# A change to a kernel

A Trainium2 kernel in Tile. Each change is traced through the code before it is run; then its result is given, and at the end why.

## The inputs

From the reference program:

~~~python
D_MODEL = 2048
BATCH = 1
SEQ = 256
DEPTH = 1
D_CONV = 1024
CONV_K = 3
N_HEADS = 16
N_KV_HEADS = 4
HEAD_DIM = 64
D_ATTN = N_HEADS * HEAD_DIM
D_KV = N_KV_HEADS * HEAD_DIM
D_MIX = D_CONV + D_ATTN
D_IN = 3 * D_CONV + D_ATTN + 2 * D_KV
WINDOW = 128
ATTN_BLOCK = 128
N_GROUPS = 4
EXPERTS_PER_GROUP = 8
N_EXPERTS = N_GROUPS * EXPERTS_PER_GROUP
TOP_K = 2
D_EXPERT = 512
MOE_BLOCK = 256
PLE_DIM = 256
EPS = 1e-6
NEG_INF = -1e30
kernel_name = "hymba_conv_swa_hiermoe_ple"
_drawn_inputs = setup_inputs
def setup_inputs(seed: int = 0) -> dict:
    key = jax.random.key(seed)
    ks = jax.random.split(key, 24)
    f32 = jnp.float32
    def nrm(k, shape, scale):
        return jax.random.normal(k, shape, f32) * scale
    def gain(k, shape):
        return 1.0 + 0.02 * jax.random.normal(k, shape, f32)
    L = DEPTH
    return {
        "x": nrm(ks[0], (BATCH, SEQ, D_MODEL), 1.0),
        "p": nrm(ks[1], (DEPTH, BATCH, SEQ, PLE_DIM), 1.0),
        "norm_mix": gain(ks[2], (L, D_MODEL)),
        "w_in": nrm(ks[3], (L, D_MODEL, D_IN), D_MODEL ** -0.5),
        "conv_w": nrm(ks[4], (L, CONV_K, D_CONV), CONV_K ** -0.5),
        "q_norm": gain(ks[5], (L, HEAD_DIM)),
        "k_norm": gain(ks[6], (L, HEAD_DIM)),
        "sinks": nrm(ks[7], (L, N_HEADS), 0.5),
        "out_norm_conv": gain(ks[8], (L, D_CONV)),
        "out_norm_attn": gain(ks[9], (L, D_ATTN)),
        "w_out": nrm(ks[10], (L, D_MIX, D_MODEL), D_MIX ** -0.5),
        "norm_ffn": gain(ks[11], (L, D_MODEL)),
        "w_group": nrm(ks[12], (L, D_MODEL, N_GROUPS), D_MODEL ** -0.5),
        "b_group": nrm(ks[13], (L, N_GROUPS), 0.01),
        "w_router": nrm(ks[14], (L, D_MODEL, N_EXPERTS), D_MODEL ** -0.5),
        "b_router": nrm(ks[15], (L, N_EXPERTS), 0.01),
        "w_gate": nrm(ks[16], (L, N_EXPERTS, D_MODEL, D_EXPERT), D_MODEL ** -0.5),
        "w_up": nrm(ks[17], (L, N_EXPERTS, D_MODEL, D_EXPERT), D_MODEL ** -0.5),
        "w_down": nrm(ks[18], (L, N_EXPERTS, D_EXPERT, D_MODEL), D_EXPERT ** -0.5),
        "norm_ple": gain(ks[19], (L, D_MODEL)),
        "w_ple_gate": nrm(ks[20], (L, D_MODEL, D_MODEL), D_MODEL ** -0.5),
        "w_ple": nrm(ks[21], (L, PLE_DIM, D_MODEL), PLE_DIM ** -0.5),
    }
def setup_inputs(seed=0):
    import zlib
    import numpy as np
    out = dict(_drawn_inputs(seed))
    spreads = {}
    factors = {'q_norm': 8.535,
     'k_norm': 9.678,
     'out_norm_conv': 9.261,
     'b_group': 35.029,
     'b_router': 25.957,
     'norm_ple': 64.0,
     'sinks': 8.0,
     'out_norm_attn': 7.223,
     'norm_ffn': 4.246}
    for name, (base, spread) in spreads.items():
        noise = np.random.default_rng([zlib.crc32(name.encode()), seed]).standard_normal(out[name].shape)
        drawn = base * np.exp(spread * noise) if base else spread * noise
        out[name] = __import__('jax').numpy.asarray(drawn.astype(out[name].dtype))
    for name, factor in factors.items():
        out[name] = (out[name] * factor).astype(out[name].dtype)
    return out
~~~

## The kernel

This version passes the check below. Parts that the changes do not touch are left out, as marked.

~~~python
from contextlib import ExitStack
import concourse.bass as bass
import concourse.tile as tile
from concourse import mybir
from concourse._compat import with_exitstack
F32 = mybir.dt.float32
F32R = mybir.dt.float32r
BF16 = mybir.dt.bfloat16
I32 = mybir.dt.int32
AF = mybir.ActivationFunctionType
OP = mybir.AluOpType
AX = mybir.AxisListType
T, D = 256, 2048
DC, DA = 1024, 1024
NH, NKV, HD = 16, 4, 64
NE, NG, EPG, DE = 32, 4, 8, 512
EPS = 1e-6
BIG = 1e30
CAP = 32
NW = NE // 4
NSLOT = 23
NEG_D = -1e30
@with_exitstack
def kernel_body(ctx: ExitStack, tc: tile.TileContext, I, out):
# ... lines 25 to 30 left out
    C = ctx.enter_context(tc.tile_pool(name="const", bufs=1))
    W = ctx.enter_context(tc.tile_pool(name="work", bufs=2))
    R = ctx.enter_context(tc.tile_pool(name="ring", bufs=NSLOT))
    PS = ctx.enter_context(tc.tile_pool(name="ps", bufs=4, space=bass.MemoryType.PSUM))
    DR = ctx.enter_context(tc.tile_pool(name="dr", bufs=1, space=bass.MemoryType.DRAM))
    spill = DR.tile([2, 128, D], F32, name="spill")
    PA = ctx.enter_context(tc.tile_pool(name="pa", bufs=2, space=bass.MemoryType.PSUM))
    ctx.enter_context(tc.manual_schedule())
    used, KEEP = [0], [0]
    def reserve(n):
        KEEP[0] += n
    def alloc(shape, dt, name):
        used[0] += 1
        if name != "ld":
            KEEP[0] = max(KEEP[0] - 1, 0)
        assert used[0] <= NSLOT, (name, used, KEEP, nxt, loads[nxt[0]][0])
        return R.tile(shape, dt, name=name, tag="ring")
    loads, nxt, arrived = [], [0], {}
    def want(key, shape, src):
        loads.append((key, shape, src))
    def pump():
        while nxt[0] < len(loads) and used[0] < NSLOT - KEEP[0]:
            key, shape, src = loads[nxt[0]]
            t = alloc(shape, F32, "ld")
            for i, part in enumerate(src if isinstance(src, list) else [src]):
                nc.sync.dma_start(t[:, i] if isinstance(src, list) else t, part)
            arrived[key] = t
            nxt[0] += 1
    def free(n=1):
        used[0] -= n
        pump()
    def ps():
        return PS.tile([128, 512], F32, name="pst", tag="ps")
    def pa():
        return PA.tile([128, 2, 512], F32, name="pat", tag="pa")
    def w2(shape, name, dt=F32):
        return W.tile(shape, dt, name=name, tag="w2", bufs=6)
# ... lines 68 to 75 left out
    KORD = [2, 3, 0, 1]
# ... lines 77 to 79 left out
    def want_gu(w):
        for j4 in range(4):
            for nm, wt in (("g", w_gate), ("u", w_up)):
                for e in range(4 * w, 4 * w + 4):
                    want((nm, e, j4), [128, 4, 512],
                         wt[e].rearrange("(p j) f -> p j f", j=16)[:, 4 * j4:4 * j4 + 4, :])
    def want_d(w, c0, n):
        m = 512 // n
        for e in range(4 * w, 4 * w + 4, m):
            want(("d", e, c0), [128, m, 4, n],
                 [w_down[e + i].rearrange("(j p) n -> p j n", p=128)[:, :, c0:c0 + n] for i in range(m)])
    TC = [(0, 512), (512, 512), (1024, 512), (1536, 256), (1792, 256)]
# ... lines 92 to 98 left out
    def want_pg(c0, cn, n0):
        kn = cn // 128
        want(("pg", c0, n0), [128, kn, 2048 // kn],
             w_pg_v[:, c0 // 128:(c0 + cn) // 128, n0:n0 + 2048 // kn])
    for c0, cn in TC:
        kn = cn // 128
        for w in range(NW):
            if w == NW - 1 and (c0, cn) == TC[-1]:
                want_pg(c0, cn, 0)
            want_d(w, c0, cn)
        for n0 in range(0, D, 2048 // kn):
            if n0 or (c0, cn) != TC[-1]:
                want_pg(c0, cn, n0)
# ... lines 112 to 123 left out
    vec = C.tile([128, 128], F32, name="vec")
    vec1 = C.tile([16, 128], F32, name="vec1")
    nc.sync.dma_start(vec1, I["norm_mix"][0].rearrange("(k p) -> k p", p=128))
    pump()
    eps = C.tile([128, 1], F32, name="eps")
    nc.vector.memset(eps, EPS)
    one1 = C.tile([128, 1], F32, name="one1")
    nc.vector.memset(one1, 1.0)
    junk = C.tile([128, 1], F32, name="junk")
    nc.scalar.activation(junk, eps, AF.Sqrt)
    ij = C.tile([128, 128], F32, name="ij")
    nc.gpsimd.iota(ij, pattern=[[1, 128]], base=0, channel_multiplier=-1,
                   allow_small_or_imprecise_dtypes=True)
    ident = C.tile([128, 128], F32, name="ident")
    nc.vector.tensor_scalar(ident, ij, 0.0, None, op0=OP.is_equal)
    nc.gpsimd.dma_start(vec[88:89, 0:64], I["q_norm"])
    nc.gpsimd.dma_start(vec[88:89, 64:128], I["q_norm"])
# ... lines 141 to 147 left out
    sink = C.tile([128, NH], F32, name="sink")
    nc.gpsimd.dma_start(sink, rb(I["sinks"], NH))
    onesbd = C.tile([128, 128], F32, name="onesbd")
# ... lines 151 to 153 left out
    dist = C.tile([128, 384], F32, name="dist")
    nc.gpsimd.iota(dist[:, 0:128], pattern=[[1, 128]], base=0, channel_multiplier=-1,
                   allow_small_or_imprecise_dtypes=True)
    nc.gpsimd.iota(dist[:, 128:384], pattern=[[1, 256]], base=-128, channel_multiplier=-1,
                   allow_small_or_imprecise_dtypes=True)
    nc.gpsimd.affine_select(dist[:, 0:128], dist[:, 0:128], [[-1, 128]], OP.is_ge, NEG_D,
                            base=0, channel_multiplier=1)
# ... lines 161 to 164 left out
    slope = C.tile([128, 2, NH], F32, name="slope")
# ... lines 166 to 168 left out
    bias = C.tile([128, 36], F32, name="bias")
    nc.gpsimd.dma_start(bias[:, 0:NG], rb(I["b_group"], NG))
    nc.gpsimd.dma_start(bias[:, NG:36], rb(I["b_router"], NE))
    gffn = C.tile([128, 16], F32, name="gffn")
    nc.gpsimd.dma_start(gffn, I["norm_ffn"][0].rearrange("(p j) -> p j", j=16))
    wr = C.tile([128, 16, 36], F32, name="wr")
    nc.gpsimd.dma_start(wr[:, :, 0:NG], I["w_group"][0].rearrange("(k p) n -> p k n", p=128))
    nc.gpsimd.dma_start(wr[:, :, NG:36], I["w_router"][0].rearrange("(k p) n -> p k n", p=128))
    nsink = C.tile([128, NH], F32, name="nsink")
# ... lines 178 to 181 left out
    ss4 = C.tile([128, 2, 2], F32, name="ss4")
    rstd = C.tile([128, 4], F32, name="rstd")
# ... lines 184 to 188 left out
    nc.vector.tensor_add(rstd[:, 0:2], ss4[:, :, 0], ss4[:, :, 1])
    nc.scalar.activation(rstd[:, 2:4], rstd[:, 0:2], AF.Sqrt, bias=eps, scale=1.0 / D)
    nc.vector.reciprocal(rstd[:, 0:2], rstd[:, 2:4])
    def x_norm(h):
        hs = slice(512 * h, 512 * h + 512)
        nc.scalar.activation(xn[0][:, hs], xt[0][:, hs], AF.Copy, scale=rstd[:, 0:1])
        nc.vector.tensor_scalar(xn[1][:, hs], xt[1][:, hs], rstd[:, 1:2], None, op0=OP.mult)
    gmx = C.tile([128, 16], F32, name="gmx")
    vT = C.tile([128, 96], F32, name="vT")
# ... lines 198 to 201 left out
    gqk = C.tile([128, 1], F32, name="gqk")
    def vec_cols():
        pv = ps()
        nc.tensor.transpose(pv[:, 0:90], vec[0:90, :], ident[0:90, 0:90])
        nc.vector.tensor_copy(vT[:, 0:90], pv[:, 0:90])
        nc.vector.scalar_tensor_tensor(gqk, vT[:, 88:89], HD ** -0.5, vT[:, 89:90], op0=OP.mult, op1=OP.mult)
        nc.gpsimd.tensor_mul(wr, wr, g_ffn_k[:, :, None].to_broadcast([128, 16, 36]))
    def x_split(k2):
        pt = ps()
        for kk in range(2):
            k = 2 * k2 + kk
            for i in range(2):
                nc.tensor.transpose(pt[:, 256 * kk + 128 * i:256 * kk + 128 * i + 128],
                                    xn[i][:, 128 * k:128 * k + 128], ident)
        for kk in range(2):
            k = 2 * k2 + kk
            src = pt[:, 256 * kk:256 * kk + 256]
            xh, xl = xs[k // 4][:, k % 4, 0:256], xs[k // 4][:, k % 4, 256:512]
            nc.scalar.activation(xh, src, AF.Copy, scale=gmx[:, k:k + 1])
            nc.vector.scalar_tensor_tensor(xl, src, gmx[:, k:k + 1], xh.bitcast(F32),
                                           op0=OP.mult, op1=OP.subtract)
# ... lines 223 to 225 left out
    AHEAD = 3
    def split(i, src, shape):
        t = wsl[i % len(wsl)].rearrange("p (a s b) -> p a s b", a=shape[0], s=2)
        nc.scalar.copy(t[:, :, 0], src)
        nc.vector.tensor_sub(t[:, :, 1], src, t[:, :, 0].bitcast(F32))
        wsp[i] = t
    def prep(i):
        if i >= len(granules):
            return
        kind, a, b, q = granules[i]
        if kind == "in":
            split(i, arrived[a, b][:, 4 * q:4 * q + 4, :], [4, 256])
        else:
            split(i, arrived["wo", a, b][:, 2 * q:2 * q + 2, :], [2, 512])
        if q == 1:
            free()
    def keep_warm(n):
        for _ in range(n):
            nc.tensor.matmul(ps(), ident, wr.rearrange("p k n -> p (k n)")[:, 0:512], start=True, stop=True)
    bgq, deferred = [], []
    def defer(n, fn):
        deferred.append([n, fn])
    def run_deferred():
        for d in deferred:
            d[0] -= 1
        while deferred and deferred[0][0] <= 0:
            deferred.pop(0)[1]()
    def bg():
        while bgq:
            try:
                next(bgq[0])
                return
            except StopIteration:
                bgq.pop(0)
    def drain():
        while bgq:
            bg()
    def halves(pt, dst):
        lo = w2([128, 2, 256], "lo")
        nc.scalar.copy(lo, pt[:, :, 256:512])
        nc.vector.tensor_add(dst, pt[:, :, 0:256], lo)
    def k_norm():
# ... lines 268 to 270 left out
        vec_cols()
        pt = ps()
        nc.tensor.matmul(pt, onesbd, sq, start=True, stop=True)
        yield
        rs = w2([128, 2, 256], "rs")
        nc.scalar.activation(rs, pt.rearrange("p (a b) -> p a b", a=2), AF.Sqrt, bias=eps, scale=1.0 / HD)
        yield
        for b in range(2):
# ... lines 279 to 283 left out
    rq = C.tile([128, 2, NH], F32, name="rq")
    prq = [None]
    def q_sums(u):
# ... lines 287 to 290 left out
        if u == 0:
            prq[0] = ps()
        pv = prq[0][:, 0:32].rearrange("p (t h) -> p t h", t=2)
        for b in range(2):
            for tt in range(2):
                h = 4 * u + 2 * b
                nc.tensor.matmul(pv[:, tt, h:h + 2], sq[:, b, 128 * tt:128 * tt + 128], onesbd[:, 0:128:64],
                                 start=True, stop=True)
        yield
        if u == 3:
            nc.scalar.activation(rq, pv, AF.Sqrt, bias=eps, scale=1.0 / HD)
            nc.vector.reciprocal(rq, rq)
            nc.vector.tensor_mul(rq, rq, slope[:, 1, None, :].to_broadcast([128, 2, NH]))
    def attention():
# ... lines 305 to 309 left out
        def scores(b):
            kb, kh = b // 4, (b // 2) % 2
            sp[b] = [ps(), ps()]
            for s in range(2):
                rows = slice(64 * s, 64 * s + 64)
                kk = (kT if kh == s else kS)[rows, kb, :]
                nc.tensor.matmul(sp[b][s][:, 0:128], qT[rows, b, 0:128], kk[:, 0:128], start=True, stop=True)
                nc.tensor.matmul(sp[b][s][:, 128:384], qT[rows, b, 128:256], kk, start=True, stop=True)
        def softmax(b):
            S = Sb[:, b % 2]
# ... lines 320 to 324 left out
            sm = W.tile([128, 2, 12], F32, name="sm")
# ... lines 326 to 334 left out
        def exps(b):
            S, sm = Sb[:, b % 2], sms[b]
            nm, den, es = sm[:, :, 4:6], sm[:, :, 6:8], sm[:, :, 8:10]
            for s in range(2):
                for n, a, m in ((0, 0, 128), (1, 128, 256)):
                    nc.scalar.activation(S[:, s, a:a + m], S[:, s, a:a + m], AF.Exp, bias=nm[:, s, n:n + 1],
                                         scale=2.0 ** (-(2 * b + s + 1) / 2.0), accum_out=den[:, s, n:n + 1])
            nc.scalar.activation(es, es, AF.Exp)
        def normalize(b):
            S, sm = Sb[:, b % 2], sms.pop(b)
            den, es = sm[:, :, 6:8], sm[:, :, 8:10]
            nc.vector.tensor_add(den, den, es)
            nc.vector.reciprocal(den, den)
            for n, a, m in ((0, 0, 128), (1, 128, 256)):
                nc.gpsimd.tensor_mul(S[:, :, a:a + m], S[:, :, a:a + m],
                                     den[:, :, n:n + 1].to_broadcast([128, 2, m]))
        def transposes(b):
            S = Sb[:, b % 2]
            tp[b] = [ps(), ps()]
            for s in range(2):
                for c3 in range(3):
                    cs = slice(128 * c3, 128 * c3 + 128)
                    nc.tensor.transpose(tp[b][s][:, cs], S[:, s, cs], ident)
        def tcopy(b):
            pT = pTb[(b // 2) % 2]
            nc.scalar.copy(pT[:, 2 * (b % 2), :], tp[b][0][:, 0:384])
            nc.vector.tensor_copy(pT[:, 2 * (b % 2) + 1, :], tp[b][1][:, 0:384])
        def values(g):
            pT = pTb[g % 2]
            py = ps()
            pyv = py.rearrange("p (b t) -> p b t", b=2)
            vs = slice(HD * g, HD * g + HD)
            for i in range(2):
                for s in range(2):
                    rows = slice(64 * s, 64 * s + 64)
                    if i == 0:
                        nc.tensor.matmul(pyv[rows], V[:, 0, vs], pT[:, s:4:2, 0:256], start=True, stop=False)
                    else:
                        nc.tensor.matmul(pyv[rows, :, 128:256], V[:, 1, vs], pT[:, s:4:2, 256:384],
                                         start=False, stop=True)
            return pyv
        for t in range(11):
# ... lines 377 to 381 left out
            if 0 <= t - 1 < 8:
                exps(t - 1)
            pyv = values((t - 3) // 2) if t - 3 >= 0 and t % 2 == 0 else None
            yield
            if 0 <= t - 1 < 8:
                normalize(t - 1)
            if pyv is not None:
                y = w2([128, 2, 256], "y")
                nc.vector.tensor_copy(y, pyv)
# ... lines 391 to 398 left out
    def mixed(kb, y, sacc, gcol, eng):
        sq = w2([128, 2, 256], "sq")
        eng.tensor_mul(sq, y, y)
        eng.tensor_add(sacc, sacc, sq)
        def parts():
            for b in range(2):
                nc.scalar.activation(y[:, b], y[:, b], AF.Copy, scale=gcol((kb + b) % 8))
            m = mx[kb // 4]
            ms = slice(kb % 4, kb % 4 + 2)
            nc.scalar.copy(m[:, ms, 0:256], y)
            nc.gpsimd.tensor_sub(m[:, ms, 256:512], y, m[:, ms, 0:256].bitcast(F32))
        defer(1, parts)
    conv_st = {}
    def evac_in(name, pt):
        if name == "k":
            halves(pt, kT)
            bgq.append(k_norm())
        elif name == "v":
            halves(pt, V)
        elif name[0] == "q":
            u = int(name[1])
            halves(pt, qT[:, 2 * u:2 * u + 2, :])
            bgq.append(q_sums(u))
            if u == 3:
                bgq.append(attention())
        elif name[0] == "c":
            conv_st["c"] = w2([128, 2, 256], "cS")
            halves(pt, conv_st["c"])
        elif name[0] == "h":
            cp = int(name[1])
            hS = w2([128, 2, 256], "hS")
# ... lines 430 to 432 left out
            def taps():
                z = w2([128, 2, 256], "z")
                for b in range(2):
                    cb = 2 * cp + b
                    nc.scalar.activation(z[:, b, :], u[:, b, 2:258], AF.Copy, scale=cw(2, cb))
                for k in (1, 0):
                    for b in range(2):
                        nc.vector.scalar_tensor_tensor(z[:, b, :], u[:, b, k:k + 256], cw(k, 2 * cp + b),
                                                       z[:, b, :], op0=OP.mult, op1=OP.add)
                conv_st["z"] = z
            defer(1, taps)
        else:
            cp = int(name[1])
            if cp % 2 == 0:
# ... lines 447 to 449 left out
            nc.vector.tensor_mul(y, y, conv_st["z"])
            mixed(2 * cp, y, sqc, g_oc, nc.vector if cp == 3 else nc.gpsimd)
    rac = C.tile([128, 2, 2], F32, name="rac")
    lgp = [None, None]
    ssq = C.tile([128, 2, 4], F32, name="ssq")
    def out_norms():
        pt = ps()
        for i, acc_ in enumerate((sqa, sqc)):
            for tt in range(2):
# ... lines 459 to 462 left out
        nc.scalar.activation(rac, pt[:, 0:4].rearrange("p (i t) -> p i t", i=2), AF.Sqrt, bias=eps,
                             scale=1.0 / 1024)
        nc.vector.reciprocal(rac, rac)
        for tt in range(2):
            lgp[tt] = ps()
    def router_chunk(c):
        hT = w2([128, 4, 128], "hT"), w2([128, 4, 128], "hT")
        pts = []
        yield
        for tt in range(2):
            pt = ps()
            pts.append(pt)
            for kk in range(4):
                k = 4 * c + kk
                nc.tensor.transpose(pt[:, 128 * kk:128 * kk + 128], xt[tt][:, 128 * k:128 * k + 128], ident)
        yield
        for tt in range(2):
            (nc.vector.tensor_copy if tt else nc.scalar.copy)(hT[tt].rearrange("p a b -> p (a b)"), pts[tt])
        for tt in range(2):
            scr = w2([128, 512], "scr")
# ... lines 483 to 485 left out
        for tt in range(2):
# ... lines 487 to 489 left out
    def evac_out(c, part, pt):
        cs = slice(512 * c, 512 * c + 512)
        for tt in range(2):
            nc.vector.scalar_tensor_tensor(xt[tt][:, cs], pt[:, tt], rac[:, part, tt:tt + 1], xt[tt][:, cs],
                                           op0=OP.mult, op1=OP.add)
        if part == 1:
            bgq.append(router_chunk(c))
    def products(i, pt):
        ws = wsp.pop(i)
        kind, name, hf, q = granules[i]
        if kind == "in":
            for kk in range(4):
                k = 8 * hf + 4 * q + kk
                xk = xs[k // 4][:, k % 4, :]
                first, last = k == 0, k == 15
                if name == "v":
                    for tt in range(2):
                        tsl = slice(128 * tt, 128 * tt + 128)
                        nc.tensor.matmul(pt[:, tt, :], xk[:, tsl], ws[:, kk].rearrange("p a b -> p (a b)"),
                                         start=first, stop=False)
                        nc.tensor.matmul(pt[:, tt, 0:256], xk[:, 256 + 128 * tt:384 + 128 * tt], ws[:, kk, 0],
                                         start=False, stop=last)
                else:
                    for b in range(2):
                        bs = slice(128 * b, 128 * b + 128)
                        nc.tensor.matmul(pt[:, b, :], ws[:, kk, 0, bs], xk, start=first, stop=False)
                        nc.tensor.matmul(pt[:, b, 0:256], ws[:, kk, 1, bs], xk[:, 0:256],
                                         start=False, stop=last)
            return
        k4 = hf
        for tt in range(2):
            for kk in range(2):
                b = 2 * q + kk
                first = k4 in (0, 2) and b == 0
                last = k4 in (1, 3) and b == 3
                mh = mx[k4][:, b, 128 * tt:128 * tt + 128]
                ml = mx[k4][:, b, 256 + 128 * tt:384 + 128 * tt]
                nc.tensor.matmul(pt[:, tt], mh, ws[:, kk, 0], start=first, stop=False)
                nc.tensor.matmul(pt[:, tt], mh, ws[:, kk, 1], start=False, stop=False)
                nc.tensor.matmul(pt[:, tt], ml, ws[:, kk, 0], start=False, stop=last)
    pv1 = ps()
    nc.tensor.transpose(pv1[:, 0:16], vec1, ident[0:16, 0:16])
    nc.vector.tensor_copy(gmx, pv1[:, 0:16])
    x_norm(0)
# ... lines 534 to 543 left out
    pt = None
    RES = {"q1": 5, "q3": 1, "b1": 1}
    n_in = len(cols) * 4
    for i, (kind, a, b, q) in enumerate(granules):
        if i < n_in:
            start, stop = i % 4 == 0, i % 4 == 3
        else:
            start, stop = (i - n_in) % 4 == 0, (i - n_in) % 4 == 3
        if i == len(granules) - 12:
            reserve(4)
        if start:
            pt = pa()
        products(i, pt)
        if i < 2:
# ... lines 558 to 562 left out
        run_deferred()
        if stop and kind == "in":
            evac_in(a, pt)
            if a in RES:
                reserve(RES[a])
        elif stop:
            evac_out(a, 0 if b in (2, 3) else 1, pt)
        if i == n_in:
            assert not bgq
            bgq.append(out_norms())
            free(6)
        bg()
# ... lines 575 to 577 left out
    rt = C.tile([128, 2, 8], F32, name="rt")
    rs2, gw, m1, m2, w1, w2c = (rt[:, :, i:i + 1] for i in range(6))
    nc.vector.tensor_reduce(rs2, ssq, axis=AX.X, op=OP.add)
    nc.scalar.activation(rs2, rs2, AF.Sqrt, bias=eps, scale=1.0 / D)
    nc.vector.reciprocal(rs2, rs2)
    L = C.tile([128, 2, 36], F32, name="L")
    for tt in range(2):
        nc.vector.scalar_tensor_tensor(L[:, tt], lgp[tt][:, 0:36], rs2[:, tt], bias, op0=OP.mult, op1=OP.add)
    iot = C.tile([128, 32], F32, name="iot")
    nc.gpsimd.iota(iot, pattern=[[1, 32]], base=0, channel_multiplier=0, allow_small_or_imprecise_dtypes=True)
    iob = iot[:, None, :].to_broadcast([128, 2, 32])
    Lg, Le = L[:, :, 0:NG], L[:, :, NG:36]
    gt = C.tile([128, 2, 16], F32, name="gt")
    gm, t1 = rt[:, :, 6:7], rt[:, :, 7:8]
    et = C.tile([128, 5, 2, 32], F32, name="et")
    def first_max(src, n, mcol, tmp, oh):
        nc.vector.tensor_reduce(mcol, src, axis=AX.X, op=OP.max)
        nc.vector.tensor_tensor(tmp, src, mcol.to_broadcast([128, 2, n]), op=OP.is_equal)
        nc.vector.scalar_tensor_tensor(tmp, tmp, -100.0, iob[:, :, 0:n], op0=OP.mult, op1=OP.add)
        nc.vector.tensor_reduce(t1, tmp, axis=AX.X, op=OP.min)
        nc.vector.tensor_tensor(oh, tmp, t1.to_broadcast([128, 2, n]), op=OP.is_equal)
# ... lines 599 to 609 left out
    asg = C.tile([128, 2, 32], BF16, name="asg")
    nc.vector.tensor_add(asg, oh1, oh2)
    tri = C.tile([128, 2, 128], BF16, name="tri")
    nc.vector.tensor_scalar(tri[:, 0], ij, 0.0, None, op0=OP.is_gt)
    nc.vector.memset(tri[:, 1], 1.0)
    keep_warm(6)
    pr_ = ps()
    nc.tensor.matmul(pr_[:, 0:32], tri[:, 0], asg[:, 0], start=True, stop=True)
    pr2 = ps()
    nc.tensor.matmul(pr2[:, 0:32], tri[:, 1], asg[:, 0], start=True, stop=False)
    nc.tensor.matmul(pr2[:, 0:32], tri[:, 0], asg[:, 1], start=False, stop=True)
    nc.vector.tensor_sub(m2, m2, m1)
    nc.scalar.activation(m2, m2, AF.Exp)
# ... lines 623 to 626 left out
    rk = C.tile([128, 2, 32], F32, name="rk")
    for tt, pp in ((0, pr_), (1, pr2)):
# ... lines 629 to 633 left out
    for tt in range(2):
        nc.scalar.dma_start(spill[tt], hmid[tt])
    cnt = C.tile([128, 32], F32, name="cnt")
    cnti = C.tile([1, 40], I32, name="cnti")
    ov = C.tile([128, 2, 32], F32, name="ov")
    def overflow_counts():
        pc = ps()
        for tt in range(2):
            nc.tensor.matmul(pc[:, 0:32], tri[:, 1], asg[:, tt], start=tt == 0, stop=tt == 1)
        nc.vector.tensor_scalar(cnt, pc[:, 0:32], float(CAP), 0.0, op0=OP.subtract, op1=OP.max)
        nc.vector.tensor_copy(cnti[0:1, 0:32], cnt[0:1, :])
        nc.vector.tensor_reduce(cnti[0:1, 32:33], cnti[0:1, 0:32], axis=AX.X, op=OP.max)
        nc.vector.tensor_scalar(ov, rk, float(CAP), None, op0=OP.is_ge)
        nc.vector.tensor_mul(ov, ov, aw)
# ... lines 648 to 651 left out
    def select(w):
        es = slice(4 * w, 4 * w + 4)
        sel[w] = w2([128, 4, 128], "sel")
        for tt in range(2):
            o = sel[w][:, tt].rearrange("p (e s) -> p e s", e=4)
            nc.vector.tensor_tensor(o, iot[:, None, :].to_broadcast([128, 4, 32]),
                                    rk[:, tt, es, None].to_broadcast([128, 4, 32]), op=OP.is_equal)
            nc.gpsimd.tensor_mul(sel[w][:, 2 + tt].rearrange("p (e s) -> p e s", e=4), o,
                                 aw[:, tt, es, None].to_broadcast([128, 4, 32]))
            nc.vector.tensor_scalar(sel[w][:, tt], sel[w][:, tt], rs2[:, tt], None, op0=OP.mult)
        xg[w] = alloc([128, 16, 128], F32, "xg")
    def gather(w, j4):
        pt = ps()
        for jj in range(4):
            j = 4 * j4 + jj
            for tt in range(2):
                nc.tensor.matmul(pt[:, 128 * jj:128 * jj + 128], hmid[tt][:, j::16], sel[w][:, tt],
                                 start=tt == 0, stop=tt == 1)
        nc.vector.tensor_tensor(xg[w][:, 4 * j4:4 * j4 + 4, :], pt.rearrange("p (j s) -> p j s", j=4),
                                gffn[:, 4 * j4:4 * j4 + 4, None].to_broadcast([128, 4, 128]), op=OP.mult)
    def select_t(w):
        pt = ps()
        for tt in range(2):
            nc.tensor.transpose(pt[:, 128 * tt:128 * tt + 128], sel[w][:, 2 + tt], ident)
        nc.scalar.copy(swT(w), pt[:, 0:256])
    def gate_up(w):
        pt = pa()
        g = xg[w]
        if w + 1 < NW:
            reserve(1)
        for j4 in range(4):
            if j4 == 0 and w == NW - 1:
                reserve(6)
            for n, nm in enumerate("gu"):
                for jj in range(4):
                    j = 4 * j4 + jj
                    for e in range(4):
                        wt = arrived[nm, 4 * w + e, j4]
                        nc.tensor.matmul(pt[32 * e:32 * e + 32, n, :], g[:, j, 32 * e:32 * e + 32],
                                         wt[:, jj, :], start=j == 0, stop=j == 15,
                                         tile_position=(0, 32 * e))
                free(4)
                if w == 0 and j4 == 0:
                    gather(0, 2 + n)
            if j4 == 0 and w == 0:
                select_t(0)
            if j4 == 1 and w + 1 < NW:
                select(w + 1)
            if j4 == 2 and w + 1 < NW:
                for jn in range(4):
                    gather(w + 1, jn)
                select_t(w + 1)
        free(1)
        sg = w2([128, 512], "sg")
        nc.scalar.activation(sg, pt[:, 0], AF.Sigmoid)
        hh = w2([128, 512], "hh")
        nc.vector.tensor_mul(hh, pt[:, 0], sg)
        nc.vector.tensor_mul(hh, pt[:, 1], hh)
        p2 = ps()
        for j in range(4):
            nc.tensor.transpose(p2[:, 128 * j:128 * j + 128], hh[:, 128 * j:128 * j + 128], ident)
        nc.scalar.copy(hTw(w), p2)
    ple = [None, None]
    def ple_product():
        ptile = arrived["p"]
        pT = alloc([128, 2, 256], F32, "plT")
        for k in range(2):
            pt = ps()
            for tt in range(2):
                nc.tensor.transpose(pt[:, 128 * tt:128 * tt + 128], ptile[:, tt, 128 * k:128 * k + 128], ident)
            nc.scalar.copy(pT[:, k], pt[:, 0:256])
        for tt in range(2):
            ple[tt] = alloc([128, D], F32, "ple")
        for n in range(4):
            ns = slice(512 * n, 512 * n + 512)
            for tt in range(2):
                pt = ps()
                for k in range(2):
                    nc.tensor.matmul(pt, pT[:, k, 128 * tt:128 * tt + 128], arrived["ple", k][:, ns],
                                     start=k == 0, stop=k == 1)
                nc.scalar.copy(ple[tt][:, ns], pt)
        free(4)
    keep_warm(3)
    select(0)
    gather(0, 0)
    gather(0, 1)
    for w in range(NW):
        gate_up(w)
        if w == 1:
            overflow_counts()
        if w == 4:
            reserve(3)
        if w == 5:
            ple_product()
    acc = hmid
    gs = [alloc([128, D], F32, "gs") for _ in range(2)]
    wsl[:] = [alloc([128, 2048], F32R, f"wsq{i}") for i in range(3)]
    hs = alloc([128, 4, 512], F32R, "hs")
    ss5 = C.tile([128, 2, 5], F32, name="ss5")
    rs5 = C.tile([128, 2, 1], F32, name="rs5")
    def down(ci):
        c0, cn = TC[ci]
        m, last = 512 // cn, ci == len(TC) - 1
        cs = slice(c0, c0 + cn)
        ys = [None] * NW
        po = pa()
        def scatter(w):
            for tt in range(2):
                nc.tensor.matmul(po[:, tt, 0:cn], swT(w)[:, 128 * tt:128 * tt + 128], ys[w],
                                 start=w == 0, stop=w == NW - 1)
        for w in range(NW):
            pt = ps()
            hv = hTw(w).rearrange("p (j s) -> p j s", j=4)
            if w == NW - 1 and last:
                drain()
                wsl.append(alloc([128, 2048], F32R, "wsq"))
                prep_pg(ci, 0)
                prep_pg(ci, 1)
                keep_warm(4)
            for eg in ((0, 1), (2, 3)) if m == 2 else (range(4),):
                for j in range(4):
                    for e in eg:
                        d = arrived["d", 4 * w + e - e % m, c0][:, e % m, j, :]
                        nc.tensor.matmul(pt[32 * e:32 * e + 32, 0:cn], hv[:, j, 32 * e:32 * e + 32], d,
                                         start=j == 0, stop=j == 3, tile_position=(0, 32 * e))
            free(4 // m)
            if w:
                scatter(w - 1)
            ys[w] = w2([128, cn], "y")
            nc.scalar.copy(ys[w], pt[:, 0:cn])
            bg()
            if w == 4 and last:
                nc.scalar.activation(junk, eps, AF.Sqrt)
        scatter(NW - 1)
        for i in range(4 if last else 1):
            if not bgq:
                prep_pg(ci, i)
        for tt in range(2):
            nc.vector.tensor_add(acc[tt][:, cs], po[:, tt, 0:cn], acc[tt][:, cs])
    def pg_steps(ci):
        return [(n, q) for n in range(4) for q in range(TC[ci][1] // 256)]
    def prep_pg(ci, i):
        c0, cn = TC[ci]
        kn, nu = cn // 128, 2048 * 128 // cn
        steps = pg_steps(ci)
        if i < len(steps) and i not in wsp:
            n, q = steps[i]
            n0 = 512 * n // nu * nu
            split(i, arrived["pg", c0, n0][:, 2 * q:2 * q + 2, 512 * n - n0:512 * n - n0 + 512], [2, 512])
            if 512 * n + 512 == n0 + nu and q == kn // 2 - 1:
                free()
    def gate_product(ci):
        c0, cn = TC[ci]
        cs, kn, k0 = slice(c0, c0 + cn), cn // 128, c0 // 128
        last = ci == len(TC) - 1
        fin = []
        def finish(n, tt, sg):
            ns = slice(512 * n, 512 * n + 512)
            if n == 3:
                nc.vector.tensor_mul(sg, sg, ple[tt][:, ns])
            nc.vector.tensor_add(sg, sg, acc[tt][:, ns])
            nc.sync.dma_start(out[128 * tt:128 * tt + 128, ns], sg)
        for tt in range(2):
            pt2 = ps()
            for kk in range(kn):
                nc.tensor.transpose(pt2[:, 128 * kk:128 * kk + 128],
                                    acc[tt][:, c0 + 128 * kk:c0 + 128 * kk + 128], ident)
            tm = w2([128, 4, 128], "tm")
            nc.vector.tensor_tensor(tm[:, 0:kn], pt2.rearrange("p (k t) -> p k t", k=4)[:, 0:kn],
                                    g_ple[:, k0:k0 + kn, None].to_broadcast([128, kn, 128]), op=OP.mult)
            hh = hs[:, 0:kn, 128 * tt:128 * tt + 128]
            nc.scalar.copy(hh, tm[:, 0:kn])
            nc.vector.tensor_sub(hs[:, 0:kn, 256 + 128 * tt:384 + 128 * tt], tm[:, 0:kn], hh.bitcast(F32))
        steps = pg_steps(ci)
        prep_pg(ci, 0)
        for tt in range(2):
            scr = w2([128, 512], "scr")
            nc.scalar.activation(scr[:, 0:cn], acc[tt][:, cs], AF.Square, accum_out=ss5[:, tt, ci:ci + 1])
        if last:
            nc.vector.tensor_reduce(rs5, ss5, axis=AX.X, op=OP.add)
            nc.scalar.activation(rs5, rs5, AF.Sqrt, bias=eps, scale=1.0 / D)
            nc.vector.reciprocal(rs5, rs5)
        for i, (n, q) in enumerate(steps):
            if not last:
                prep_pg(ci, i + 1)
            if q == 0:
                pt = pa()
            ws = wsp.pop(i)
            for kk in range(2):
                b = 2 * q + kk
                for tt in range(2):
                    mh = hs[:, b, 128 * tt:128 * tt + 128]
                    ml = hs[:, b, 256 + 128 * tt:384 + 128 * tt]
                    nc.tensor.matmul(pt[:, tt], mh, ws[:, kk, 0], start=b == 0, stop=False)
                    nc.tensor.matmul(pt[:, tt], mh, ws[:, kk, 1], start=False, stop=False)
                    nc.tensor.matmul(pt[:, tt], ml, ws[:, kk, 0], start=False, stop=b == kn - 1)
            ns = slice(512 * n, 512 * n + 512)
            if q == kn // 2 - 1:
                for tt in range(2):
                    if ci == 0:
                        nc.scalar.copy(gs[tt][:, ns], pt[:, tt])
                    else:
                        nc.vector.tensor_add(gs[tt][:, ns], pt[:, tt], gs[tt][:, ns])
                    if last:
                        sg = w2([128, 512], "sg")
                        nc.scalar.activation(sg, gs[tt][:, ns], AF.Sigmoid, scale=rs5[:, tt])
                        if n < 3:
                            nc.gpsimd.tensor_mul(sg, sg, ple[tt][:, ns])
                        fin.append((n, tt, sg))
                    if len(fin) > 2:
                        finish(*fin.pop(0))
            yield
        for f in fin:
            finish(*f)
    for ci in range(len(TC)):
        down(ci)
        drain()
        bgq.append(gate_product(ci))
    drain()
    def overflow():
        ring = lambda shape, name: R.tile(shape, F32, name=name, tag="ring")
        xf = [ring([128, 8, 256], f"xf{i}") for i in range(2)]
        hm = [ring([128, D], f"hm{i}") for i in range(2)]
        ecur = C.tile([128, 1], F32, name="ecur")
        ohe = C.tile([128, 32], F32, name="ohe")
        wc = C.tile([128, 2], F32, name="wc")
        nc.vector.memset(ecur, 0.0)
        for tt in range(2):
            nc.sync.dma_start(hm[tt], spill[tt])
            nc.vector.tensor_scalar(hm[tt], hm[tt], rs2[:, tt], None, op0=OP.mult)
            for j4 in range(4):
                pt = ps()
                for jj in range(4):
                    nc.tensor.transpose(pt[:, 128 * jj:128 * jj + 128], hm[tt][:, 4 * j4 + jj::16], ident)
                nc.vector.tensor_tensor(xf[j4 // 2][:, 4 * (j4 % 2):4 * (j4 % 2) + 4, 128 * tt:128 * tt + 128],
                                        pt.rearrange("p (j s) -> p j s", j=4),
                                        gffn[:, 4 * j4:4 * j4 + 4, None].to_broadcast([128, 4, 128]), op=OP.mult)
        def expert(e):
            pts = [pa(), pa()]
            for j4 in range(4):
                for n, wt in enumerate((w_gate, w_up)):
                    t = ring([128, 4, 512], "wl")
                    src = wt[bass.ds(e, 1)].rearrange("o (p j) f -> (o p) j f", j=16)
                    nc.sync.dma_start(t, src[:, 4 * j4:4 * j4 + 4, :])
                    for jj in range(4):
                        j = 4 * j4 + jj
                        for tt in range(2):
                            nc.tensor.matmul(pts[tt][:, n], xf[j // 8][:, j % 8, 128 * tt:128 * tt + 128],
                                             t[:, jj], start=j == 0, stop=j == 15)
            hT = [w2([128, 4, 128], "oT") for _ in range(2)]
            for tt in range(2):
                nc.vector.tensor_scalar(ohe, iot, ecur, None, op0=OP.is_equal)
                nc.vector.tensor_mul(ohe, ohe, ov[:, tt])
                nc.vector.tensor_reduce(wc[:, tt:tt + 1], ohe, axis=AX.X, op=OP.add)
                hh = w2([128, 512], "hh")
                nc.scalar.activation(hh, pts[tt][:, 0], AF.Sigmoid)
                nc.vector.tensor_mul(hh, pts[tt][:, 0], hh)
                nc.vector.tensor_mul(hh, pts[tt][:, 1], hh)
                pt = ps()
                for j in range(4):
                    nc.tensor.transpose(pt[:, 128 * j:128 * j + 128], hh[:, 128 * j:128 * j + 128], ident)
                nc.scalar.copy(hT[tt].rearrange("p a b -> p (a b)"), pt)
            for c in range(4):
                cs = slice(512 * c, 512 * c + 512)
                t = ring([128, 4, 512], "wl")
                src = w_down[bass.ds(e, 1)].rearrange("o (j p) n -> p (o j) n", p=128)
                nc.sync.dma_start(t, src[:, :, cs])
                for tt in range(2):
                    pt = ps()
                    for j in range(4):
                        nc.tensor.matmul(pt, hT[tt][:, j], t[:, j], start=j == 0, stop=j == 3)
                    nc.vector.scalar_tensor_tensor(acc[tt][:, cs], pt, wc[:, tt:tt + 1], acc[tt][:, cs],
                                                   op0=OP.mult, op1=OP.add)
        with tc.For_i(0, NE, 1) as e:
            more = nc.values_load(cnti[0:1, bass.ds(e, 1)], min_val=0, max_val=T,
                                  skip_runtime_bounds_check_because="a count of at most 256 tokens")
            with tc.If(more > 0):
                expert(e)
            nc.vector.tensor_scalar(ecur, ecur, 1.0, None, op0=OP.add)
        aT = [ring([128, 8, 256], f"aT{i}") for i in range(2)]
        for tt in range(2):
            for c in range(4):
                scr = w2([128, 512], "scr")
                nc.scalar.activation(scr, acc[tt][:, 512 * c:512 * c + 512], AF.Square,
                                     accum_out=ss5[:, tt, c:c + 1])
                pt = ps()
                for kk in range(4):
                    k = 4 * c + kk
                    nc.tensor.transpose(pt[:, 128 * kk:128 * kk + 128], acc[tt][:, 128 * k:128 * k + 128], ident)
                nc.vector.tensor_tensor(aT[c // 2][:, 4 * (c % 2):4 * (c % 2) + 4, 128 * tt:128 * tt + 128],
                                        pt.rearrange("p (k t) -> p k t", k=4),
                                        g_ple[:, 4 * c:4 * c + 4, None].to_broadcast([128, 4, 128]), op=OP.mult)
        nc.vector.tensor_reduce(rs5, ss5[:, :, 0:4], axis=AX.X, op=OP.add)
        nc.scalar.activation(rs5, rs5, AF.Sqrt, bias=eps, scale=1.0 / D)
        nc.vector.reciprocal(rs5, rs5)
        for n in range(4):
            ns = slice(512 * n, 512 * n + 512)
            pt = pa()
            for c in range(4):
                t = ring([128, 4, 512], "wl")
                nc.sync.dma_start(t, w_pg_v[:, 4 * c:4 * c + 4, ns])
                for kk in range(4):
                    k = 4 * c + kk
                    for tt in range(2):
                        nc.tensor.matmul(pt[:, tt], aT[k // 8][:, k % 8, 128 * tt:128 * tt + 128], t[:, kk],
                                         start=k == 0, stop=k == 15)
            for tt in range(2):
                sg = w2([128, 512], "sg")
                nc.scalar.activation(sg, pt[:, tt], AF.Sigmoid, scale=rs5[:, tt])
                nc.vector.tensor_mul(sg, sg, ple[tt][:, ns])
                nc.vector.tensor_add(sg, sg, acc[tt][:, ns])
                nc.sync.dma_start(out[128 * tt:128 * tt + 128, ns], sg)
    any_more = nc.values_load(cnti[0:1, 32:33], min_val=0, max_val=T,
                              skip_runtime_bounds_check_because="a count of at most 256 tokens")
    with tc.If(any_more > 0):
        overflow()
_INS = ['x', 'p', 'norm_mix', 'w_in', 'conv_w', 'q_norm', 'k_norm', 'sinks', 'out_norm_conv',
        'out_norm_attn', 'w_out', 'norm_ffn', 'w_group', 'b_group', 'w_router', 'b_router',
        'w_gate', 'w_up', 'w_down', 'norm_ple', 'w_ple_gate', 'w_ple']
_OUTS = [((1, T, D), 'float32')]
def kernel(**inputs):
    import numpy as _np
    import concourse.bacc as _bacc
    from concourse.bass_utils import run_bass_kernel_spmd as _run
    nc = _bacc.Bacc("TRN2", target_bir_lowering=False, num_devices=1)
    arrays, aps = {}, {}
    for name in _INS:
        a = _np.ascontiguousarray(inputs[name])
        arrays[f"in_{name}_dram"] = a
        aps[name] = nc.dram_tensor(f"in_{name}_dram", a.shape, mybir.dt.from_np(a.dtype),
                                   kind="ExternalInput").ap()
    shape, dtype = _OUTS[0]
    o = nc.dram_tensor("out_0_dram", shape, mybir.dt.from_np(_np.dtype(dtype)), kind="ExternalOutput").ap()
# ... lines 985 to 989 left out
~~~

## The check

Each version is built for the chip and then run in the instruction-level simulator with its race detector on. The run must end, and the outputs must be finite and agree with the reference within bounds. A version can fail by a data race, a semaphore race, a deadlock, NaN or inf, wrong values, a read of memory that it has not written, or a refusal by the build. The simulator fills memory that was never written with NaN and refuses most reads of bytes that still belong to an earlier tile. Tile gives a tile its slot at its first write; tiles of one tag take their slots in the order in which the code first writes them, while other ready work may be reordered; a deadlock over slots is found when the kernel is built.

## Change 1, to the kernel above

~~~diff
--- before.py
+++ after.py
@@ -749,6 +749,7 @@
     hs = alloc([128, 4, 512], F32R, "hs")
     ss5 = C.tile([128, 2, 5], F32, name="ss5")
     rs5 = C.tile([128, 2, 1], F32, name="rs5")
+    early = {}
     def down(ci):
         c0, cn = TC[ci]
         m, last = 512 // cn, ci == len(TC) - 1
@@ -767,7 +768,13 @@
                 wsl.append(alloc([128, 2048], F32R, "wsq"))
                 prep_pg(ci, 0)
                 prep_pg(ci, 1)
-                keep_warm(4)
+                pt1 = pa()
+                early[1] = [pt1[:, 0], pt1[:, 1]]
+                early[2] = [ps(), ps()]
+                for n in (1, 2):
+                    for tt in range(2):
+                        nc.tensor.matmul(early[n][tt], ident, gs[tt][:, 512 * n:512 * n + 512],
+                                         start=True, stop=False)
             for eg in ((0, 1), (2, 3)) if m == 2 else (range(4),):
                 for j in range(4):
                     for e in eg:
@@ -783,11 +790,10 @@
             if w == 4 and last:
                 nc.scalar.activation(junk, eps, AF.Sqrt)
         scatter(NW - 1)
-        for i in range(4 if last else 1):
-            if not bgq:
-                prep_pg(ci, i)
         for tt in range(2):
             nc.vector.tensor_add(acc[tt][:, cs], po[:, tt, 0:cn], acc[tt][:, cs])
+        if not bgq:
+            prep_pg(ci, 0)
     def pg_steps(ci):
         return [(n, q) for n in range(4) for q in range(TC[ci][1] // 256)]
     def prep_pg(ci, i):
@@ -823,7 +829,8 @@
             nc.scalar.copy(hh, tm[:, 0:kn])
             nc.vector.tensor_sub(hs[:, 0:kn, 256 + 128 * tt:384 + 128 * tt], tm[:, 0:kn], hh.bitcast(F32))
         steps = pg_steps(ci)
-        prep_pg(ci, 0)
+        for i in range(4 if last else 1):
+            prep_pg(ci, i)
         for tt in range(2):
             scr = w2([128, 512], "scr")
             nc.scalar.activation(scr[:, 0:cn], acc[tt][:, cs], AF.Square, accum_out=ss5[:, tt, ci:ci + 1])
@@ -834,27 +841,29 @@
         for i, (n, q) in enumerate(steps):
             if not last:
                 prep_pg(ci, i + 1)
+            ready = last and n in early
             if q == 0:
-                pt = pa()
+                pt = early[n] if ready else pa()
+                pt = pt if ready else [pt[:, 0], pt[:, 1]]
             ws = wsp.pop(i)
-            for kk in range(2):
-                b = 2 * q + kk
-                for tt in range(2):
+            for tt in range(2):
+                for kk in range(2):
+                    b = 2 * q + kk
                     mh = hs[:, b, 128 * tt:128 * tt + 128]
                     ml = hs[:, b, 256 + 128 * tt:384 + 128 * tt]
-                    nc.tensor.matmul(pt[:, tt], mh, ws[:, kk, 0], start=b == 0, stop=False)
-                    nc.tensor.matmul(pt[:, tt], mh, ws[:, kk, 1], start=False, stop=False)
-                    nc.tensor.matmul(pt[:, tt], ml, ws[:, kk, 0], start=False, stop=b == kn - 1)
+                    nc.tensor.matmul(pt[tt], mh, ws[:, kk, 0], start=b == 0 and not ready, stop=False)
+                    nc.tensor.matmul(pt[tt], mh, ws[:, kk, 1], start=False, stop=False)
+                    nc.tensor.matmul(pt[tt], ml, ws[:, kk, 0], start=False, stop=b == kn - 1)
             ns = slice(512 * n, 512 * n + 512)
             if q == kn // 2 - 1:
                 for tt in range(2):
                     if ci == 0:
-                        nc.scalar.copy(gs[tt][:, ns], pt[:, tt])
-                    else:
-                        nc.vector.tensor_add(gs[tt][:, ns], pt[:, tt], gs[tt][:, ns])
+                        nc.scalar.copy(gs[tt][:, ns], pt[tt])
+                    elif not ready:
+                        nc.vector.tensor_add(gs[tt][:, ns], pt[tt], gs[tt][:, ns])
                     if last:
                         sg = w2([128, 512], "sg")
-                        nc.scalar.activation(sg, gs[tt][:, ns], AF.Sigmoid, scale=rs5[:, tt])
+                        nc.scalar.activation(sg, pt[tt] if ready else gs[tt][:, ns], AF.Sigmoid, scale=rs5[:, tt])
                         if n < 3:
                             nc.gpsimd.tensor_mul(sg, sg, ple[tt][:, ns])
                         fin.append((n, tt, sg))
~~~

### Trace

1. The diff, hunk by hunk.
- Hunk 1: adds the Python dict `early`. No buffer.
- Hunk 2: in `down(4)` at `w == 7`, `keep_warm(4)` is replaced by one tile `pt1` of tag `pa` (2 slots, 2 banks each) and two tiles of tag `ps` (4 slots, 1 bank each), written by four identity matmuls from `gs[tt][:, 512:1024]` and `gs[tt][:, 1024:1536]`.
- Hunk 3: the `prep_pg` loop after `scatter(7)` becomes one call `prep_pg(ci, 0)` after the `acc` adds.
- Hunk 4: `gate_product` now calls `prep_pg` for i = 0..3 when `last`. Touches `wsl`, `wsp`, tag `ring`.
- Hunk 5: loops over `tt` and `kk` swap; steps n = 1, 2 of the last chunk accumulate on `early[n]` without `start`, skip the add into `gs`, and the sigmoid reads PSUM.

2. Shapes of the last chunk. `TC[4] = (1792, 256)`, so `m = 2`, `kn = 2`, `nu = 1024`, and `pg_steps(4)` is (0,0), (1,0), (2,0), (3,0). Every step has `q == 0` and `q == kn // 2 - 1`. `ready` holds for i = 1 and 2.

3. The seeding matmuls. Operands: `ident` [128,128] F32 in SBUF, moving `gs` slice [128,512] F32 in SBUF, output [128,512] fp32, which is 2 KiB per partition, one bank. Is `gs` complete? `drain()` stands above the new lines and finishes `gate_product(3)`, so `gs` holds chunks 0 to 3. All columns were first written by `nc.scalar.copy(gs[tt][:, ns], pt[tt])` at `ci == 0`. The Trainium skill, page "PSUM — Partial Sum Buffer", states that a nonzero seed goes in through an identity matmul with the first flag, and that this flag clears written-bits only in its own bank. Each `early[n][tt]` has a bank to itself, so the later `start=False` matmuls add to the seed. The values are sound.

4. Removed `keep_warm(4)`. It wrote four `ps` tiles that nothing read. No data wait goes with it.

5. Tag `pa`, 2 slots. `po = pa()` is first written in `scatter(0)` at w = 1 and holds slot one. The tiles of `gate_product(3)` used slot two, and the last is released by its add into `gs`, inside `drain()`. `pt1` then takes slot two and keeps it until the sigmoids of step i = 1. `po` is released by the two adds into `acc`. Step 0 takes that slot and releases it at its adds into `gs`. Step 3 takes the next free one. No cycle here.

6. Tag `ps`, 4 slots, in order of first write. `lgp` was last read into `L`, and `pr_`, `pr2`, `pc` have readers long before `down`; the lines that read `pr_` and `pr2` are left out. At w = 7 the call `pt = ps()` comes first, but its first write follows the seeds. Order: `early[2][0]`, `early[2][1]`, `pt` of w = 7, then `pt2` for tt = 0 and tt = 1. The w = 6 `pt` is released by `nc.scalar.copy(ys[w], ...)`. The two early tiles hold two slots until step 2. `pt` takes the third and is released by its copy into `ys[7]`. `pt2` for tt = 0 takes the fourth, and tt = 1 takes the slot `pt` gave back. The steps allocate no `ps` tile: step 0 and 3 use `pa`. Peak is 4 of 4, and every release precedes the write that needs it.

7. `prep_pg` calls for ci < 4. After `scatter(7)`, `bgq` is empty for ci = 0. For ci = 1..3 the previous generator has 8 yields and `bg()` runs 8 times, so it is still queued and the call is skipped, as before. The move behind the `acc` adds only shifts one VectorE `tensor_sub`. In `gate_product`, `range(1)` equals the old single call.

8. `prep_pg` calls for ci = 4. `drain()` empties `bgq` and `wsp`. `wsl` grows to four entries, and i = 0, 1 are split at w = 7. The call after the adds finds `0 in wsp` and does nothing. In `gate_product(4)`, i = 0, 1 are skipped and i = 2, 3 go to `wsl[2]`, `wsl[3]`, each distinct, before any `wsp.pop`. They read `arrived["pg", 1792, 1024]`. Has it been pumped? It is the last load that the printed `for c0, cn in TC` loop queues, and the old code read it earlier, right after `scatter(7)`, following the same `free` calls. No `alloc` is added between. The final `free()` at i = 3 comes later, and the printed loop queues nothing behind that load.

9. ScalarE and VectorE neighbours of the moved splits. They now follow the `hs` copies and subtractions, and precede the Square activations. They read a DMA-loaded tile and write `wsl[2]`, last read by matmuls of `gate_product(3)`, and `wsl[3]`, appended at w = 7. Neither split depends on anything issued later.

10. The swapped loops. For `kn = 4`, bank tt receives b = 0, 1 at q = 0 and b = 2, 3 at q = 1. `start` falls on the first matmul of b = 0, `stop` on the third of b = 3. `pt` stays a list across q, since it is set only at `q == 0`. The views `pt[:, 0]`, `pt[:, 1]` lie at bytes 0 and 2048, separate banks, so the start of tt = 1 leaves tt = 0 untouched.

11. Open groups across other matmuls. Between the seed and step 1 the TensorE runs the w = 7 products, `scatter(6)`, `scatter(7)`, transposes and step 0. These target `pt`, `po`, `pt2` and the step 0 tile. All are other live tiles, each padded to whole banks, so none clears the seeded bits.

12. The sigmoid from PSUM. `nc.scalar.activation(sg, pt[tt], AF.Sigmoid, scale=rs5[:, tt])` has a PSUM input and an SBUF output, legal for ScalarE; `rs5` is written above the loop. It reads seed plus chunk 4, the same sum the add into `gs` formed. It comes after all six matmuls of its bank, and Tile orders it. No VectorE instruction touches the early banks, since the add is skipped. `nc.gpsimd.tensor_mul(sg, sg, ...)` stays in SBUF. `gs` columns 512 to 1535 lack chunk 4, but `finish` reads `sg`, `ple`, `acc`, and `overflow` recomputes the gate from `acc`.

13. Tag `w2`, 6 slots: the sequence of tiles and the `fin` queue are unchanged. All early tiles are released before `tc.If(any_more > 0)`.

14. Weighing. No fault follows from the printed lines. The riskiest new access is the `start=False` accumulation on `early[2]`, held in two of four `ps` slots; it is closed by the `start=True` seed after `drain()` and by the count in step 6. The forecast is a pass, with a slot deadlock as the residual risk.

Verdict before the run: it passes the check (chance of passing: 88 in 100).

### Result

The version passed the check.

## Why change 1 passed

A near version deadlocked:

~~~text
DeadlockException: Deadlock detected!
Tile pat_6676 (needed by I-6680, InstMatmult from kernel.py::775) is waiting for a slot of tag 'pa' of pool 'pa' (bufs=2); all of that tag's slots are held by pat_6408, pat_6675.
If the tiles on a line above must be live at the same time, raise bufs= for their tag or give some of them another tag.
  line 993, in kernel: with tile.TileContext(nc) as tc:
~~~

From that version to this one:

~~~diff
--- before.py
+++ after.py
@@ -769,5 +769,6 @@
                 prep_pg(ci, 0)
                 prep_pg(ci, 1)
-                early[1] = [pa()[:, tt] for tt in range(2)]
+                pt1 = pa()
+                early[1] = [pt1[:, 0], pt1[:, 1]]
                 early[2] = [ps(), ps()]
                 for n in (1, 2):
~~~

The tightest place is tag `pa`, which has `bufs=2`. In `down(4)`, `po` holds one slot from `scatter(0)` until the two adds into `acc`. That leaves one slot at `w == NW - 1`. The lines `pt1 = pa()` and `early[1] = [pt1[:, 0], pt1[:, 1]]` take one tile and use its two banks as the two seeds, so two tiles are live in two slots.

The near version has `[pa()[:, tt] for tt in range(2)]`, which calls `pa()` twice. Its message shows pat_6676 waiting while pat_6408 and pat_6675 hold both slots; these are likely `po` and the first seed tile. Line 775 of that version is the seeding matmul, so the waiting InstMatmult is the second seed. `po` is released only after `scatter(NW - 1)`, and the first seed tile only after step 1 of `gate_product(4)`. Both need matmuls that the code issues after the waiting one.

The deciding rule comes from the code and the message: tiles of one tag that must be live together cannot exceed `bufs`. Tile found this while building, so no program resulted. The blamed seeding matmul also stands in the passing version, protected by the single `pa()` call.

The values rest on the Trainium skill, page "PSUM — Partial Sum Buffer": a nonzero seed enters through an identity matmul with the first flag. The chip itself: not run.

The trace in hindsight. Step 5 decided it: `po` plus `pt1` make two live tiles in two slots, the count that the near version breaks. Steps 3, 5 and 8 give `drain()` work that it does not do. `TC[3] = (1536, 256)` gives `gate_product(3)` four steps, so the `bg()` calls at w = 0 to 3 run them, with the last add into `gs`, and the call at w = 4 removes the generator. `drain()` at w = 7 finds `bgq` empty. The conclusions stand: `gs` is complete and the second `pa` slot is free before the seeds.

Step 14 named the accumulation on `early[2]`, with its `ps` count, as the riskiest place, while the near run shows the `pa` count to be as tight. The result settles the residual doubt about a slot deadlock for `pa`, `ps` and `ring`.

Step 6 rested on left-out lines for the readers of `pr_` and `pr2`. Step 8 rested on left-out lines around the load queue, and on the earlier read in the passing code, for the arrival of `arrived["pg", 1792, 1024]`; the pass settles that key. The trace named no second fault.

To carry over. When a change opens a PSUM accumulator early and keeps it across a later phase, count the allocation calls, including those inside a comprehension, and add the tiles of that tag already held. Compare the sum with `bufs`, and check whether each holder's release needs an instruction issued after the new first write.
